# A change to a kernel

A Trainium2 kernel in raw Bass. Each change is traced through the code before it is run; then its result is given, and at the end why.

## The inputs

From the reference program:

~~~python
D_MODEL = 1024
BATCH = 1
SEQ = 256
DEPTH = 2
D_MIX = D_MODEL
D_RG = D_MIX // 2
RG_BLOCKS = 8
RG_BLOCK_W = D_RG // RG_BLOCKS
CONV_W = 4
RG_C = 8.0
GLA_HEADS = 4
GLA_VD = D_MIX - D_RG
GLA_KD = GLA_VD // 2
GLA_DK = GLA_KD // GLA_HEADS
GLA_DV = GLA_VD // GLA_HEADS
GLA_RANK = 16
GLA_TAU = 16.0
GLA_CHUNK = 64
D_IN = 2 * D_RG + 2 * GLA_KD + 2 * GLA_VD + GLA_RANK
D_FF = 2816
N_EXPERTS = 8
TOP_K = 2
N_DENSE = (DEPTH + 1) // 2
N_MOE = DEPTH // 2
EPS = 1e-6
CHUNK = 64
Q_BLOCK = 128
MLA_HEADS = 8
Q_LORA = 384
KV_LORA = 256
QK_NOPE = 64
QK_ROPE = 32
V_HEAD = 64
ROPE_THETA = 10000.0
MLSTM_HEADS = 8
MLSTM_HEAD_DIM = 64
MLSTM_W = MLSTM_HEADS * MLSTM_HEAD_DIM
MLSTM_CONV = 4
FFN_CONV = 3
MLA_W = MLA_HEADS * V_HEAD
IN_SIZES = (Q_LORA, KV_LORA, QK_ROPE,
            MLSTM_W, MLSTM_W, MLSTM_W, MLSTM_W,
            MLSTM_HEADS, MLSTM_HEADS,
            D_MODEL, D_MODEL)
IN_COLS = sum(IN_SIZES)
_drawn_inputs = setup_inputs
def setup_inputs(seed=0):
    out = dict(first_inputs(seed))
    for name, value in second_inputs(seed + 1).items():
        if name != "x":
            out[name + "_2"] = value
    return out
def setup_inputs(seed=0):
    import zlib
    import numpy as np
    out = dict(_drawn_inputs(seed))
    spreads = {}
    factors = {'rg_conv_b': 4.186,
     'rg_ba': 8.0,
     'rg_bx': 8.0,
     'gla_bg': 3.702,
     'gla_norm_g': 3.716,
     'norm_mix_w_2': 8.0,
     'q_norm_w_2': 8.0,
     'kv_norm_w_2': 8.0,
     'mlstm_conv_b_2': 64.0,
     'mlstm_head_norm_w_2': 8.0,
     'norm_ffn_w_2': 5.994,
     'ffn_conv_b_2': 6.382,
     'final_norm_w_2': 8.128}
    for name, (base, spread) in spreads.items():
        noise = np.random.default_rng([zlib.crc32(name.encode()), seed]).standard_normal(out[name].shape)
        drawn = base * np.exp(spread * noise) if base else spread * noise
        out[name] = __import__('jax').numpy.asarray(drawn.astype(out[name].dtype))
    for name, factor in factors.items():
        out[name] = (out[name] * factor).astype(out[name].dtype)
    return out
~~~

## The kernel

This version passes the check below. Parts that the changes do not touch are left out, as marked.

~~~python
import itertools
from collections import Counter
from contextlib import ExitStack
import numpy as np
import concourse.bass as bass
from concourse import mybir
F32 = mybir.dt.float32
F32R = mybir.dt.float32r
I32 = mybir.dt.int32
U32 = mybir.dt.uint32
ALU = mybir.AluOpType
ACT = mybir.ActivationFunctionType
AX_X = mybir.AxisListType.X
P = 128
T = 256
TB = T // P
# ... lines 17 to 20 left out
EXPERTS = 8
# ... lines 22 to 42 left out
C_ONES, C_IDENT, C_PAIR, C_GLA, C_CAUSAL, C_CHUNKMASK, C_SWAP, C_RESET, C_LT, C_INV, C_RANK = (
    0, 256, 384, 512, 640, 1024, 1408, 1536, 1792, 1856, 1857)
C_COLS = 1985
# ... lines 46 to 60 left out
ri_psum rope_ready scores_psum silu_done sp_exp states_sb stored u_ready units_used up_done v_sb
# ... lines 62 to 65 left out
moe_spread moe_added dn_down moe_y moe_y_low routing_psum logits_sb dn_psum z_up mla_sb half_used down_part rows_hi later_in small_zero final_x final_scale out_sb_high norm_mean2
# ... lines 67 to 97 left out
def constants():
# ... lines 99 to 115 left out
    c[:, C_LT:C_LT + 64] = j < e
# ... lines 117 to 160 left out
def two_blocks(nc, d, out):
# ... lines 162 to 169 left out
    with ctx:
# ... lines 171 to 183 left out
        const = sb("const", [P, C_COLS])
# ... lines 185 to 188 left out
        router = sb("router", [P, KB, EXPERTS])
# ... lines 190 to 193 left out
        small = sb("small", [P, 256])
# ... lines 195 to 199 left out
        bank = [ctx.enter_context(nc.psum_tensor(f"bank{i}", [P, 512], F32)) for i in range(8)]
        def region(start, cols):
            return arena[:, start:start + cols]
        ones = const[:, C_ONES:C_ONES + P]
        ident = const[:, C_IDENT:C_IDENT + P]
# ... lines 205 to 228 left out
        M1 = {n: region(*v) for n, v in dict(
# ... lines 230 to 235 left out
        ROPE = {n: region(8192 + T * i, T) for i, n in enumerate(("posf", "ang", "turns", "cosa", "flag"))}
        M2 = {n: region(*v) for n, v in dict(
# ... lines 238 to 243 left out
        MF = {n: region(*v) for n, v in dict(
# ... lines 245 to 259 left out
        MS = {n: region(*v) for n, v in dict(hid=(13312, 512)).items()}
# ... lines 261 to 275 left out
        MD = {n: region(*v) for n, v in dict(
            hidden=(6144, 2048), act=(8192, 1024), gates_t=(9216, 256), gbc=(9472, 2048)).items()}
        two_diag = [region(2560 + T * i, T).rearrange("p (b t) -> p b t", b=TB) for i in range(2)]
        sum_cols = region(14336, KB * 32).rearrange("p (k c) -> p k c", k=KB)
# ... lines 280 to 284 left out
        hidden = region(2560, 512).rearrange("p (i t) -> p i t", i=2)
        def grow(name):
            return gate_rows[:, GATE_ROWS.index(name), :]
        c_rows = region(4608, P)
        X_TOKENS, PARAM_ROWS = region(7168, TB * DM), region(6144, 8 * P)
# ... lines 290 to 301 left out
        def param_loads():
            rows_in = PARAM_ROWS.rearrange("p (k f) -> p k f", k=8)
            first = [(c_rows[0:KB, :], d["c"][0].rearrange("(r f) -> r f", f=P)),
                     (c_rows[KB:2 * KB, :], d["c_2"][0].rearrange("(r f) -> r f", f=P)),
                     (const[:, 0:C_PAIR], d["const_table"][:, 0:C_PAIR])]
# ... lines 307 to 330 left out
            later = [(const[:, C_PAIR:], d["const_table"][:, C_PAIR:]),
                     (rope_sin[:, :].bitcast(I32), d["positions_2"].to_broadcast([P, T]))]
            later.append((router[:, :, :], rows(d["router_w"][0])))
            for li in range(2):
                later.append((wg2[:, li, :], d["gla_wg2"][li]))
                for n in range(2):
                    later.append((gate_b[:, li, n:n + 1],
                                  d["mlstm_gate_b_2"][li, 8 * n:8 * n + 8].unsqueeze(1)))
# ... lines 339 to 350 left out
        def _(sp):
# ... lines 352 to 431 left out
            for tb in range(TB):
                sp.wait_ge(s["out_sb"], tb + 1)
                sp.wait_ge(s["out_sb_high"], tb + 1)
                sp.dma_start(out[0, tb * P:(tb + 1) * P, :], region(2560 + tb * DM, DM)).then_inc(s["stored"], 16)
# ... lines 436 to 453 left out
        def _(pe):
            got = Counter()
            fills = Counter()
            owed = []
            def need(name, n=1):
                got[name] += n
                pe.wait_ge(s[name], got[name])
# ... lines 461 to 464 left out
            def mm(out, lhsT, rhs, start=True, stop=True, inc=None, shared=False):
                ins = nc.tensor.matmul(out, lhsT, rhs, start=start, stop=stop, skip_group_check=shared)
                if inc is not None:
                    ins.then_inc(s[inc], 1)
                elif owed:
                    ins.then_inc(s["units_used"], owed.pop())
                return ins
# ... lines 472 to 542 left out
            def norm_sum():
                fill(1)
                sq = region(0, KB * T).rearrange("p (k t) -> p k t", k=KB)
# ... lines 546 to 550 left out
            def two_norm_sums():
                fill(1)
                ready = dict(TWO_NORM_STEPS)
                for kb in range(KB):
                    if kb in ready:
                        need("norm_sq")
                    for tb in range(TB):
                        mm(bank[1][:, tb * 32:tb * 32 + 32], region(kb * T + tb * P, P), sum_cols[:, kb, :],
# ... lines 559 to 575 left out
            def keep_busy(count, b=6):
                fill(b, readers=0)
                for _ in range(count):
                    mm(bank[b][:, 0:C_PAIR], ones, const[:, 0:C_PAIR])
# ... lines 580 to 744 left out
            def mixer2(li):
# ... lines 746 to 762 left out
                mm(bank[1][:, 0:T], const[:, C_SWAP:C_SWAP + P], M2["kr"], inc="rot_psum")
# ... lines 764 to 799 left out
                mm(bank[3][:, :], const[:, C_SWAP:C_SWAP + P], M2["qr"], inc="rot_psum")
# ... lines 801 to 917 left out
                def head_sum(half, b):
                    need("headsq_sb")
                    fill(b)
                    mm(bank[b][:, :], const[:, C_PAIR:C_PAIR + P], M2["hsq"][:, half * 512:(half + 1) * 512],
# ... lines 922 to 985 left out
                    mm(out, w_hi2[:, cols], hidden_hi[:, n, :], start=(first and k % 2 == 0), stop=False, shared=True)
                    mm(out, low[:, fb2, cols], hidden_hi[:, n, :], start=False, stop=False, shared=True)
                    done = ("down_part" if k % 2 else None) if last else "down_done" if k == KB - 1 else None
                    mm(out, w_hi2[:, cols], hidden_low[:, n, :], start=False, stop=last, shared=True, inc=done)
            def ffn(kind, li, f0, beside=None):
                for b in range(8):
                    fill(b, readers=b // 4)
                for f in range(FFN_FB + 1):
                    if f < FFN_FB:
                        c, fb2 = divmod(f, 2)
                        keys = [(kind + n, li, c) for n in "13"]
                        if fb2 == 0:
                            need("split_lo", 2)
                        if f >= 2:
                            pe.wait_ge(s["g_ready"], f0 + f - 1)
                        up_split(c, [plan[k][0] for k in keys], fb2, 2 * (f % 2), first=(f == 0))
                        if fb2 == 1:
                            owed.append(2)
                    if f >= 1:
                        c, fb2 = divmod(f - 1, 2)
                        if f == FFN_FB and beside:
                            beside()
                        pe.wait_ge(s["down_lo"], f0 + f)
                        down_split(plan[(kind + "2", li, c)][0], fb2, (f - 1) % 2,
                                   (down_hi_ffn if kind == "w" else down_hi_conv)[(f - 1) % 2], f == 1, f == FFN_FB)
                        if fb2 == 1:
                            owed.append(1)
            def moe_route():
                for b in range(8):
                    fill(b, readers=0)
                fill(0)
# ... lines 1017 to 1023 stand in the diff
                for tb in range(TB):
                    for half in range(2):
                        for k in range(4):
                            ins = nc.tensor.transpose(bank[2 + 2 * tb + half][:, k * P:(k + 1) * P],
                                                      h[:, 4 * half + k, tb * P:(tb + 1) * P], ident)
                        ins.then_inc(s["htok_psum"], 1)
                need("logits_sb")
                fill(1)
                upto = const[:, C_CAUSAL:C_CAUSAL + P]
                m0, m1 = small[:, 96:104], small[:, 104:112]
                mm(bank[1][:, 0:8], upto, m0)
                mm(bank[1][:, 8:16], ones, m0, stop=False)
                mm(bank[1][:, 8:16], upto, m1, start=False)
                mm(bank[1][:, 16:24], ones, m0, stop=False)
                mm(bank[1][:, 16:24], ones, m1, start=False, inc="routing_psum")
                need("htok_sb", 5)
                for b in range(8):
                    fill(b, readers=0)
                gather(0, 0, 6)
                gather(0, 1, 4)
                need("route_ready")
            def gather(e, half, b0):
                pe.wait_ge(s["moe_picked"], e + 2)
                if e:
                    pe.wait_ge(s["moe_spread_t"], e)
                    if half:
                        pe.wait_ge(s["moe_hx_lo"], 2 * e + 2)
                for k in range(4):
                    out = bank[b0 + k // 2][:, (k % 2) * T:(k % 2 + 1) * T].rearrange("p (x q) -> p x q", x=2)
                    cols = slice((4 * half + k) * P, (4 * half + k + 1) * P)
                    for tb in range(TB):
                        mm(out, htok_hi[:, tb, cols], picks[:, :, tb, :], start=(tb == 0), stop=False)
# ... lines 1056 to 1174 left out
            def moe_dense():
                PAIR_BLOCKS = 2 * FFN_FB
                pe.sem_inc(s["dn_down"], 1)
# ... lines 1178 to 1215 left out
                def expert(pair, i, first=False, last=False):
# ... lines 1217 to 1221 left out
                    if i:
                        pe.wait_ge(s["dn_down"], pair * PAIR_BLOCKS + (PAIR_BLOCKS + 1))
                        while owed:
                            pe.sem_inc(s["units_used"], owed.pop())
# ... lines 1226 to 1230 left out
            def moe():
# ... lines 1232 to 1239 left out
                got["ada_done"] += 1
# ... lines 1241 to 1274 left out
            sq = region(0, KB * T).rearrange("p (k t) -> p k t", k=KB)
# ... lines 1276 to 1290 left out
        def _(act):
            got = Counter()
            chain = Counter()
            def need(name, n=1):
                got[name] += n
                act.wait_ge(s[name], got[name])
            def settle(ins):
                chain["act"] += 1
                ins.then_inc(act_chain, 1)
                act.wait_ge(act_chain, chain["act"])
            def tell(ins, name, *banks):
                settle(ins)
                if name:
                    act.sem_inc(s[name], 1)
                for b in banks:
                    act.sem_inc(bank_free[b], 1)
            def func(out, in_, f, **kw):
                return nc.scalar.activation(out, in_, f, **kw)
            def start():
# ... lines 1310 to 1317 left out
                for g in range(4):
# ... lines 1319 to 1321 left out
                    act.sem_inc(s["x_ready"], 2)
# ... lines 1323 to 1344 left out
            def rope():
# ... lines 1346 to 1348 left out
                act.sem_inc(s["rope_ready"], 1)
# ... lines 1350 to 1366 left out
            def squares():
                for j in range(KB // 2):
                    need("x_ready", 2)
                    func(region(j * 2 * T, 2 * T), x[:, 2 * j:2 * j + 2, :].rearrange("p k t -> p (k t)"),
                         ACT.Square).then_inc(s["norm_sq"], 1)
            def root():
                need("norm_sum")
                tell(func(region(2304, T), bank[1][:, 0:T], ACT.Sqrt, scale=1.0 / DM, bias=EPS), "norm_std", 1)
# ... lines 1375 to 1392 left out
            def two_norms(mixer):
                high(mixer[0])
                for k, n in TWO_NORM_STEPS:
                    need("x_ready", n)
                    func(region(k * T, n * T), x[:, k:k + n, :].rearrange("p k t -> p (k t)"),
# ... lines 1398 to 1404 left out
            def mixer1(li):
# ... lines 1406 to 1428 left out
                tell(func(small[:, 4:8], small[:, 4:8], ACT.Ln, bias=1.0), "sp_exp")
# ... lines 1430 to 1438 left out
                for tb in range(TB):
                    settle(func(M1["vt"][:, tb * 512:(tb + 1) * 512], bank[6 + tb][:, :], ACT.Copy))
                    act.sem_inc(bank_free[6 + tb], 1)
                act.sem_inc(s["v_sb"], 1)
# ... lines 1443 to 1487 left out
            def mixer2(li):
# ... lines 1489 to 1496 left out
                tell(func(M2["csq"], region(0, 1280), ACT.Square), "cq_sq")
# ... lines 1498 to 1555 left out
                def beside_attention(step):
                    if step == 0:
                        token_values(1)
                    elif step < 6 or step == 7:
                        unit = min(step, 6) - 1
                        used(beside[unit + 1])
                        tell(func(region(unit * 512, 512), bank[6][:, :], ACT.Copy), None, 6)
# ... lines 1563 to 1595 left out
                tell(func(M2["hsq"][:, 512:1024], M2["hm"][:, 512:1024], ACT.Square), "headsq_sb")
                tell(func(M2["gm2"], M2["gm2"], ACT.Sigmoid), "gm_sb")
                head_std(1, 2)
            def conv_last_tap(li, v, qk, g, b):
                used((("qm", "km")[g // 2], li, g % 2))
                for i in range(2):
                    b8 = 2 * g + i
                    ins = func(qk[:, b8, :], bank[b][:, i * T:(i + 1) * T], ACT.Identity,
                               scale=v[:, PACK2["conv_w"] + 24 + b8:PACK2["conv_w"] + 25 + b8],
                               bias=v[:, PACK2["conv_b"] + b8:PACK2["conv_b"] + b8 + 1])
                tell(ins, "conv_last")
            def ffn(f0):
                for f in range(FFN_FB):
                    down_rows_high("w", 0, f, f0)
                    act.wait_ge(s["up_done"], f0 + f + 1)
                    if f >= 2:
                        act.wait_ge(s["g_ready"], f0 + f - 1)
                    func(MF["act"][:, (f % 2) * T:(f % 2 + 1) * T], bank[2 * (f % 2)][:, 0:T], ACT.Silu)\
                        .then_inc(s["silu_done"], 1)
                    hidden_high(f, f0)
                    if f % 2 == 0:
                        split_high("w", 0, f // 2 + 1)
            def moe_high(n):
                slot, count, _ = plan[("moe", n // N_UNITS, n % N_UNITS)]
                act.wait_ge(slot_full[slot], 16 * count)
                if n >= MOE_HI:
                    act.wait_ge(s["units_used"], MOE0 + n - MOE_HI + 1)
                func(moe_w_hi[n % MOE_HI], ring[:, slot, :], ACT.Copy).then_inc(s["moe_hi"], 1)
            def moe_route():
                for n in range(2):
                    moe_high(n)
                for b in range(4):
# ... lines 1628 to 1634 stand in the diff
            def moe_dense():
                for j in range(4):
                    need("dn_psum")
                    func(MD["gbc"][:, j * 512:(j + 1) * 512], bank[2 + j][:, :], ACT.Copy)\
                        .then_inc(s["gbc_ready"], 1)
                for idx in range(EXPERTS * FFN_FB):
                    act.wait_ge(s["dn_psum"], 4 + idx + 1)
                    if idx >= 4:
                        act.wait_ge(s["moe_hid"], idx + 1)
                    i = idx % 4
                    func(MD["act"][:, i * T:(i + 1) * T], bank[(idx % (2 * FFN_FB)) % 4][:, 0:T], ACT.Silu)\
                        .then_inc(s["moe_silu"], 1)
                act.sem_inc(s["moe_hi"], EXPERTS * N_UNITS - 3)
            def moe_gathered():
                def gathered(e, half, b0):
                    act.wait_ge(s["moe_hx_psum"], e + half + 1)
                    for b in range(2):
                        kb = slice(4 * half + 2 * b, 4 * half + 2 * b + 2)
                        pair = bank[b0 + b][:, :].rearrange("p (k x q) -> p k x q", k=2, x=2)
                        for i in range(2):
                            ins = func(hx_hi[hx_place(e + i)][:, kb, :], pair[:, :, i, :], ACT.Copy)
                        ins.then_inc(s["moe_hx_hi"], 1)
                def prepared(e):
                    act.wait_ge(s["moe_prep"], e + 1)
                    func(small[:, 140 + e:141 + e], bank[6][:, 2 * P:2 * P + 1], ACT.Copy)
                    func(spread_t[e % 2], bank[6][:, 0:T], ACT.Copy)\
                        .then_inc(s["moe_spread_t"], 1)
                def high_turned(q):
                    width = chunk_blocks(q % MOE_CHUNKS) * P
                    act.wait_ge(s["moe_turned"], q + 1)
                    func(ht_hi[q % 2][:, 0:width], bank[2 * (q % 2)][:, 0:width], ACT.Copy)\
# ... lines 1666 to 1753 left out
            for j in range(KB // 2):
                need("x_ready", 2)
                func(region(j * 2 * T, 2 * T), x[:, 2 * j:2 * j + 2, :].rearrange("p k t -> p (k t)"),
# ... lines 1757 to 1764 left out
            for tb in range(TB):
                func(region(2560 + tb * DM + 512, 512), bank[2 * tb + 1][:, :], ACT.Copy,
                     scale=small[:, TB + tb:TB + tb + 1]).then_inc(s["out_sb_high"], 1)
        @block.vector
        def _(dve):
            got = Counter()
            chain = Counter()
            def need(name, n=1):
                got[name] += n
                dve.wait_ge(s[name], got[name])
            def settle(ins):
                chain["dve"] += 1
                ins.then_inc(dve_chain, 1)
                dve.wait_ge(dve_chain, chain["dve"])
            def tell(ins, name, *banks):
                settle(ins)
                if name:
                    dve.sem_inc(s[name], 1)
                for b in banks:
                    dve.sem_inc(bank_free[b], 1)
            def tt(out, a, b, op):
                return nc.vector.tensor_tensor(out, a, b, op)
            def ts(out, a, s1, op0, s2=None, op1=None):
                if op1 is None:
                    return nc.vector.tensor_scalar(out, a, s1, None, op0)
                return nc.vector.tensor_scalar(out, a, s1, s2, op0, op1)
            def stt(out, a, sc, b, op0, op1):
                return nc.vector.scalar_tensor_tensor(out, a, sc, b, op0, op1)
            def ada_piece(n):
# ... lines 1794 to 1797 left out
                if kb == 0:
                    ins = ts(ada_acc[:, j, :], ada_in[:, slot, :], scalar, ALU.mult)
                else:
                    dve.wait_ge(s["ada_used"], n)
                    ins = stt(ada_acc[:, j, :], ada_in[:, slot, :], scalar, ada_acc[:, j, :], ALU.mult, ALU.add)
                ins.then_inc(s["ada_used"], 1)
            def ada_finish(layer, part=ADA_SLOTS):
                dve.wait_ge(s["ada_used"], layer * ADA_PER_LAYER + part * KB)
                dve.sem_inc(s["ada_done"], 1)
# ... lines 1807 to 1810 left out
            def modulation(layer, c0, c1, b):
# ... lines 1812 to 1814 left out
                ins = tt(mod[:, c0:c1], bank[b][:, c0:c1], v[:, c0:c1], ALU.add)
                tell(ins, None, b)
                for part, name in enumerate(("norm_mix", "norm_ffn")):
                    scales = slice((3 * part + 1) * KB, (3 * part + 2) * KB)
                    if c0 <= scales.start and scales.stop <= c1:
                        settle(stt(scale_a[:, part, :], mod[:, scales], 1.0, v[:, pack[name]:pack[name] + KB],
                                   ALU.add, ALU.mult))
            def split_low(kind, li, chunk, units=(0, 1)):
                if chunk < CHUNKS:
                    for w in units:
                        need("split_hi")
                        slot = plan[(kind + "13"[w], li, chunk)][0]
                        tt(w_low[:, slot, :], ring[:, slot, :],
                           w_hi[(2 * chunk + w) % 4].bitcast(F32), ALU.subtract).then_inc(s["split_lo"], 1)
            def used(key):
                dve.wait_ge(s["units_used"], plan[key][2] + 1)
            def low(key):
                slot, hi, halves = split_parts(key)
                for cols in halves:
                    need("split_hi")
                    tt(w_low[:, slot, cols], ring[:, slot, cols], hi[:, cols].bitcast(F32), ALU.subtract)\
                        .then_inc(s["split_lo"], 1)
            def split_down(kind, li, f, f0):
                dve.wait_ge(s["down_hi"], f0 + f + 1)
                tt(hidden_low[:, f % 2, :], hidden[:, f % 2, :], hidden_hi[:, f % 2, :].bitcast(F32), ALU.subtract)\
                    .then_inc(s["down_lo"], 1)
            def down_rows_low(kind, li, f, f0):
# ... lines 1842 to 1845 left out
                tt(w_low[:, slot, rows_of], ring[:, slot, rows_of], hi[:, :].bitcast(F32), ALU.subtract)
            def split_h(norms, hi, c0):
                for kb in range(KB):
                    dve.wait_ge(s["h_ready"], norms * KB + kb + 1)
                    stt(h_low[:, kb, :], h[:, kb, :], mod[:, c0 + kb:c0 + kb + 1], hi[:, kb, :].bitcast(F32),
                        ALU.add, ALU.subtract).then_inc(s["h_lo"], 1)
            def norm(scale, out, inc, columns=None, mixer=()):
# ... lines 1853 to 1855 left out
                settle(nc.vector.reciprocal(region(2048, T), region(2304, T)))
# ... lines 1857 to 1859 left out
            def two_norms(first, second):
# ... lines 1861 to 1866 left out
                for tb in range(TB):
                    ts(two_diag[1][:, tb, :], ident, two_small(2)[:, tb:tb + 1], ALU.mult)
# ... lines 1869 to 1871 left out
                for tb in range(TB):
                    ins = ts(two_diag[0][:, tb, :], ident, two_small(3)[:, tb:tb + 1], ALU.mult)
# ... lines 1874 to 1882 left out
                dve.sem_inc(bank_free[2], 1)
# ... lines 1884 to 1887 left out
            def start():
                nc.vector.memset(small[:, 0:1], 0.0).then_inc(s["small_zero"], 1)
                need("c_act")
                for n in range(KB):
                    ada_piece(n)
                    if n == KB - 3:
                        need("norm_std")
                        nc.vector.reciprocal(region(2048, T), region(2304, T))
                dve.wait_ge(s["ada_used"], KB)
                dve.sem_inc(s["ada_done"], 1)
# ... lines 1898 to 1901 left out
            def scaled(scale, out, inc):
                for kb in range(KB):
                    stt(out[:, kb, :], x[:, kb, :], scale[:, kb:kb + 1], region(2048, T), ALU.mult, ALU.mult)\
                        .then_inc(s[inc], 1)
            def rope():
                posf, ang, turns, cosa, flag = (ROPE[n] for n in ("posf", "ang", "turns", "cosa", "flag"))
                settle(nc.vector.tensor_copy(posf, rope_sin[:, :].bitcast(I32)))
                settle(ts(ang, posf, const[:, C_INV:C_INV + 1], ALU.mult))
                settle(ts(turns, ang, float(1.0 / (2.0 * np.pi)), ALU.mult, ROUND_MAGIC, ALU.add))
                settle(ts(turns, turns, ROUND_MAGIC, ALU.subtract))
                settle(stt(ang, turns, -TWO_PI_HI, ang, ALU.mult, ALU.add))
                settle(stt(ang, turns, -TWO_PI_LO, ang, ALU.mult, ALU.add))
                settle(ts(cosa, ang, float(np.pi / 2), ALU.add))
                settle(ts(flag, cosa, float(np.pi), ALU.is_gt))
                settle(stt(cosa, flag, float(-2.0 * np.pi), cosa, ALU.mult, ALU.add))
                tell(ts(cosa, cosa, 3.1415925, ALU.min, -3.1415925, ALU.max), "ang")
                tell(ts(ang, ang, 3.1415925, ALU.min, -3.1415925, ALU.max), "ang")
            def mixer1(li):
# ... lines 1920 to 1927 left out
                if li:
                    gain = v[:, PACK1["final"]:PACK1["final"] + KB].unsqueeze(2).to_broadcast([P, KB, 16])
# ... lines 1930 to 1933 left out
                for g in range(2):
                    need("conv1")
                    used(("rgx", li, g))
                    for lag in (1, 2, 3):
                        for i in range(2):
                            b4 = 2 * g + i
                            ins = stt(u[:, b4, lag:T], bank[g][:, i * T:(i + 1) * T - lag],
                                      col("conv_w", (3 - lag) * 4 + b4), u[:, b4, lag:T], ALU.mult, ALU.add)
                        settle(ins)
                    dve.sem_inc(bank_free[g], 1)
                    low((("q", "k")[g], li, 0))
                dve.sem_inc(s["u_ready"], 1)
# ... lines 1946 to 1950 left out
                for b2 in range(2):
                    ins = ts(fx[:, b2 * T:(b2 + 1) * T], bank[4][:, b2 * T:(b2 + 1) * T], col("bg", b2), ALU.add)
# ... lines 1953 to 1957 left out
                settle(stt(M1["lf"], fx, 0.0, M1["lf"], ALU.min, ALU.subtract))
                settle(ts(M1["lf"], M1["lf"], 1.0 / 16.0, ALU.mult))
                if li == 0:
                    need("later_in", 16 * len(LATER_LOADS))
                for b2 in range(2):
                    ins = nc.vector.tensor_tensor_scan(M1["bb"][:, b2 * T:(b2 + 1) * T],
                                                       const[:, C_RESET:C_RESET + T],
                                                       M1["lf"][:, b2 * T:(b2 + 1) * T], 0.0, ALU.mult, ALU.add)
# ... lines 1966 to 1968 left out
                tt(view("qloc"), bb, bb[:, :, GLA_CHUNK // 2 - 1:GLA_CHUNK // 2].to_broadcast([P, 8, GLA_CHUNK]),
                   ALU.subtract)
                tell(stt(view("kend"), bb, -1.0, bb[:, :, GLA_CHUNK - 1:].to_broadcast([P, 8, GLA_CHUNK]),
                         ALU.mult, ALU.add), "b_ready")
                low(("gate", li, 0))
                need("sp_exp")
                settle(ts(small[:, 0:4], lam, -1.0, ALU.mult, 0.0, ALU.max))
                settle(tt(small[:, 0:4], small[:, 0:4], small[:, 4:8], ALU.add))
                ts(small[:, 8:12], small[:, 0:4], -8.0, ALU.mult)
                tell(ts(small[:, 12:16], small[:, 0:4], 8.0, ALU.mult), "rgchain_v")
# ... lines 1979 to 1989 left out
                for half, b in enumerate((7, 0)):
                    need("scores_psum")
                    mask = const[:, C_GLA:C_GLA + P].bitcast(U32).unsqueeze(1).to_broadcast([P, 4, P])
# ... lines 1993 to 1996 left out
                for n, b in enumerate((1, 2, 3)):
                    need("heads_psum")
                    for pair in range(2):
                        for hh in range(2):
# ... lines 2001 to 2004 left out
                            else:
                                ins = stt(st[r, n, pair, :], st[r, n - 1, pair, :],
                                          small[r, 16 + pair * 4 + n:17 + pair * 4 + n], upd, ALU.mult, ALU.add)
                    tell(ins, None, b)
                dve.sem_inc(s["states_sb"], 1)
                need("rgchain_m")
                settle(stt(M1["mu"], M1["rr"], 1.0, M1["mu"], ALU.add, ALU.mult))
                tell(ts(M1["mu"], M1["mu"], 1e-30, ALU.max), "rgchain_v")
# ... lines 2013 to 2018 left out
                for b4 in range(4):
                    sl = slice(b4 * T, (b4 + 1) * T)
                    ins = nc.vector.tensor_tensor_scan(M1["mu"][:, sl], M1["aa"][:, sl], M1["u"][:, sl], 0.0,
                                                       ALU.mult, ALU.add)
# ... lines 2023 to 2056 left out
            def residual(banks, gate_col, name, beside=None):
                for j, b in enumerate(banks):
# ... lines 2059 to 2061 left out
                    for i in range(2):
                        k = 2 * j + i
                        ins = stt(x[:, k, :], bank[b][:, i * T:(i + 1) * T], mod[:, gate_col + k:gate_col + k + 1],
                                  x[:, k, :], ALU.mult, ALU.add)
                    settle(ins)
                    dve.sem_inc(bank_free[b], 1)
                    dve.sem_inc(s["x_ready"], 2)
            def mixer2(li):
# ... lines 2070 to 2087 left out
                settle(ts(grow("fb"), bank[4][0:8, T:2 * T], gate_b[:, li, 1:2], ALU.add))
# ... lines 2089 to 2091 left out
                settle(stt(grow("lf"), grow("fb"), 0.0, grow("lf"), ALU.min, ALU.subtract))
                one8 = const[0:8, C_ONES:C_ONES + T]
                settle(nc.vector.tensor_tensor_scan(grow("b"), one8, grow("lf"), 0.0, ALU.mult, ALU.add))
                tell(stt(grow("a"), bank[4][0:8, 0:T], gate_b[:, li, 0:1], grow("b"), ALU.add, ALU.subtract), None, 4)
                settle(nc.vector.tensor_tensor_scan(grow("m"), one8, grow("a"), 0.0, ALU.mult, ALU.max))
                tell(tt(grow("mm"), grow("b"), grow("m"), ALU.add), "m_rows")
# ... lines 2098 to 2116 left out
                tell(tt(M2["kro"], M2["kro"], M2["kr"], ALU.add), "rot_sb")
# ... lines 2118 to 2127 left out
                tell(tt(M2["qro"], M2["qro"], M2["qr"], ALU.add), "rot_sb")
# ... lines 2129 to 2132 left out
                def masked(head):
# ... lines 2134 to 2139 left out
                    tell(stt(M2["prob"][:, o:o + 384], bank[b][:, 0:384], QK_SCALE,
                             const[:, C_CHUNKMASK:C_CHUNKMASK + 384], ALU.mult, ALU.add), None, b)
                    for qb in range(TB):
                        c0, n = (o, P) if qb == 0 else (o + P, T)
                        ins = nc.vector.tensor_reduce(small[:, c + 4 + qb:c + 5 + qb], M2["prob"][:, c0:c0 + n],
                                                      AX_X, ALU.max)
                    settle(ins)
                    tell(ts(small[:, c:c + 2], small[:, c + 4:c + 6], -1.0, ALU.mult), "att_max")
                def normalised(head):
# ... lines 2149 to 2152 left out
                    ts(M2["prob"][:, o:o + P], M2["prob"][:, o:o + P], small[:, c + 6:c + 7], ALU.mult)
                    tell(ts(M2["prob"][:, o + P:o + 384], M2["prob"][:, o + P:o + 384], small[:, c + 7:c + 8],
# ... lines 2155 to 2177 left out
                def log_weights(head):
# ... lines 2179 to 2181 left out
                    ts(wm[:, 0:T], bank[b][:, 0:T], small[:, 112 + head:113 + head], ALU.subtract, 0.0, ALU.max)
                    tell(ts(wm[:, T:384], bank[b][:, P:T], small[:, 120 + head:121 + head], ALU.subtract,
                            0.0, ALU.max), "w_arg", b)
                def weights(head):
# ... lines 2186 to 2190 left out
                    settle(tt(wm, wm, const[:, C_CAUSAL:C_CAUSAL + 384], ALU.mult))
# ... lines 2192 to 2239 left out
                for j, b in enumerate((6, 3, 4, 2)):
# ... lines 2241 to 2243 left out
                    settle(tt(h[:, 2 * j:2 * j + 2, :].rearrange("p k t -> p (k t)"), M2["gm2"][:, sl],
                              M2["brt"][:, sl], ALU.add))
                    dve.sem_inc(s["ycat_ready"], 2)
# ... lines 2247 to 2249 left out
                    ada_finish(3, 2)
                modulation(2 + li, 4 * KB, 5 * KB, 6)
            def conv_taps(v, qk, g, b):
                need("conv_last")
                for lag in (1, 2, 3):
                    for i in range(2):
                        b8 = 2 * g + i
                        ins = stt(qk[:, b8, lag:T], bank[b][:, i * T:(i + 1) * T - lag],
                                  v[:, PACK2["conv_w"] + (3 - lag) * 8 + b8:PACK2["conv_w"] + (3 - lag) * 8 + b8 + 1],
                                  qk[:, b8, lag:T], ALU.mult, ALU.add)
                    settle(ins)
                dve.sem_inc(s["conv2"], 1)
                dve.sem_inc(bank_free[b], 1)
            def ffn(f0, ada_layer):
                pieces = iter(range(ada_layer * ADA_PER_LAYER, (ada_layer + 1) * ADA_PER_LAYER))
                for f in range(FFN_FB):
                    down_rows_low("w", 0, f, f0)
                    dve.wait_ge(s["silu_done"], f0 + f + 1)
                    if f >= 2:
                        dve.wait_ge(s["down_done"], f0 + f - 1)
                    tt(hidden[:, f % 2, :], MF["act"][:, (f % 2) * T:(f % 2 + 1) * T],
                       bank[2 * (f % 2) + 1][:, 0:T], ALU.mult).then_inc(s["g_ready"], 1)
                    split_down("w", 0, f, f0)
                    if f % 2 == 0:
                        split_low("w", 0, f // 2 + 1)
                    for n in range(ADA_AT[f]):
                        ada_piece(next(pieces))
                    if f == FFN_FB - 2:
                        ada_finish(ada_layer)
                low(("rgx", 1, 0))
                residual((4, 5, 6, 7), 40, "down_part")
# ... lines 2281 to 2304 stand in the diff
                    ins = tt(htok_low[:, b // 2, cols], bank[2 + b][:, :], htok_hi[:, b // 2, cols].bitcast(F32),
                             ALU.subtract)
                ins.then_inc(s["htok_sb"], 1)
                need("routing_psum")
                settle(nc.vector.tensor_copy(small[:, 112:136], bank[1][:, 0:24]))
                dve.sem_inc(bank_free[1], 1)
                pick(0)
# ... lines 2312 to 2318 stand in the diff
                settle(nc.vector.reciprocal(small[:, 90:92], small[:, 88:90]))
                for tb in range(TB):
                    g = small[:, 64 + 8 * tb:72 + 8 * tb]
                    ins = ts(g, g, small[:, 90 + tb:91 + tb], ALU.mult)
                tell(ins, "gates_sb")
            def pick(e):
                if e >= 2:
                    dve.wait_ge(s["moe_prep"], e - 1)
                for tb in range(TB):
                    k = tb * 8 + e
                    ins = ts(picks[:, e % 2, tb, :], const[:, C_RANK:C_RANK + P], small[:, 112 + k:113 + k],
# ... lines 2330 to 2335 stand in the diff
                with dve.Else():
                    moe_gathered()
            def moe_gathered():
                def gathered(e, half, b0):
                    for b in range(2):
                        dve.wait_ge(s["moe_hx_hi"], 2 * (e + half) + b + 1)
                        kb = slice(4 * half + 2 * b, 4 * half + 2 * b + 2)
                        pair = bank[b0 + b][:, :].rearrange("p (k x q) -> p k x q", k=2, x=2)
                        for i in range(2):
                            high = hx_hi[hx_place(e + i)][:, kb, :].bitcast(F32)
                            ins = tt(hx_low[hx_place(e + i)][:, kb, :], pair[:, :, i, :], high, ALU.subtract)
                        ins.then_inc(s["moe_hx_lo"], 1)
                def low(n):
                    slot = (MOE_SLOT + n) % RING
                    dve.wait_ge(s["moe_hi"], n + 1)
                    tt(w_low[:, slot, :], ring[:, slot, :], moe_w_hi[n % MOE_HI].bitcast(F32), ALU.subtract)\
                        .then_inc(s["moe_lo"], 1)
                def low_turned(q):
                    width = chunk_blocks(q % MOE_CHUNKS) * P
                    dve.wait_ge(s["moe_ht_hi"], q + 1)
                    tt(ht_low[q % 2][:, 0:width], bank[2 * (q % 2)][:, 0:width],
                       ht_hi[q % 2][:, 0:width].bitcast(F32), ALU.subtract).then_inc(s["moe_ht_lo"], 1)
                def add(e, pairs):
                    last = e == EXPERTS - 1
                    for j in pairs:
                        dve.wait_ge(s["moe_spread"], 4 * e + j + 1)
                        b = (LAST_SPREAD_BANKS if last else SPREAD_BANKS)[j]
                        for k in (2 * j, 2 * j + 1):
                            ins = stt(x[:, k, :], bank[b][:, (k % 2) * T:(k % 2 + 1) * T],
                                      mod[:, 40 + k:41 + k], x[:, k, :], ALU.mult, ALU.add)
                            if last:
# ... lines 2367 to 2376 stand in the diff
                        n = e * N_UNITS + i
                        q = e * MOE_CHUNKS + c
                        if n + 2 < EXPERTS * N_UNITS:
                            low(n + 2)
                        if w == "w2":
                            if part == 0 and c < MOE_CHUNKS - 1:
                                low_turned(q + 1)
                            if c == MOE_CHUNKS - 1:
                                for half in range(2):
                                    dve.wait_ge(s["moe_y"], 2 * e + half + 1)
                                    high = y_hi[:, half * 512:(half + 1) * 512].bitcast(F32)
                                    stt(y_low[half][:, :], bank[4 + half][:, :], small[:, 140 + e:141 + e],
                                        high, ALU.mult, ALU.subtract).then_inc(s["moe_y_low"], 1)
                            if part == 1 and c in (0, 3):
                                ada_piece(next(pieces))
                                if c == 3 and e == EXPERTS - 1:
                                    ada_finish(2)
                            continue
                        if w == "w3" and part == (c < MOE_CHUNKS - 1):
                            width = chunk_blocks(c) * P
                            dve.wait_ge(s["moe_silu"], q + 1)
                            tt(MS["hid"][:, 0:width], MS["hid"][:, 0:width], bank[2 * (q % 2) + 1][:, 0:width],
                               ALU.mult).then_inc(s["moe_hid"], 1)
                        if c == 1 and part == 0 and w == "w3":
                            low_turned(q - 1)
                        if c == 0 and w == "w3" and e >= 1:
                            add(e - 1, (0, 1) if part == 0 else (2, 3))
                        if e % 2 and e + 1 < EXPERTS and w == "w3":
                            if c == 2 and part == 1:
                                pick(e + 1)
                            if c == 4 and part == 0:
                                pick(e + 2)
                            if c == 4 and part == 1:
                                gathered(e + 1, 0, 6)
                            if c == MOE_CHUNKS - 1:
# ... lines 2412 to 2417 stand in the diff
                dve.sem_inc(s["moe_hid"], 4)
                pieces = iter(range(2 * ADA_PER_LAYER + KB, 3 * ADA_PER_LAYER))
                done = [0]
                for e in range(EXPERTS):
                    for n in itertools.islice(pieces, 2):
                        ada_piece(n)
                    for c in range(MOE_CHUNKS):
                        for j in range(chunk_blocks(c)):
                            idx = e * FFN_FB + c * 4 + j
                            act_j = MD["act"][:, (idx % 4) * T:(idx % 4 + 1) * T]
                            dve.wait_ge(s["moe_silu"], idx + 1)
                            tt(act_j, act_j, MD["gbc"][:, e * T:(e + 1) * T], ALU.mult).then_inc(s["gated"], 1)
                            dve.wait_ge(s["gated"], idx + 1)
                            if len(done) >= 3:
                                dve.wait_ge(s["dn_down"], done[-2] + 1)
                            i = (c % 2) * 4 + j
                            tt(MD["hidden"][:, i * T:(i + 1) * T], act_j,
                               bank[(idx % (2 * FFN_FB)) % 4][:, T:2 * T], ALU.mult).then_inc(s["moe_hid"], 1)
                        done.append(done[-1] + chunk_blocks(c))
                ada_finish(2)
                dve.wait_ge(s["dn_down"], EXPERTS * FFN_FB + 1)
                for k in range(KB):
                    ins = stt(x[:, k, :], bank[4 + k // 2][:, (k % 2) * T:(k % 2 + 1) * T], mod[:, 40 + k:41 + k],
                              x[:, k, :], ALU.mult, ALU.add)
                    ins.then_inc(s["x_ready"], 1)
            def conv_ffn(li, f0):
                t1, t2 = vcol[:, 4 + 2 * li, :], vcol[:, 5 + 2 * li, :]
                c0 = f0 - F0["conv0"]
                def taps(f):
                    dve.wait_ge(s["conv_a"], c0 + f + 1)
                    for lag in (1, 2):
                        for w in range(2):
                            i = 2 * (f % 2) + w
                            blk = (2 - lag) * 2 * FFN_FB + w * FFN_FB + f
                            ins = stt(MF["cv"][:, i * T + lag:(i + 1) * T], bank[i][:, 0:T - lag],
                                      t1[:, blk:blk + 1], MF["cv"][:, i * T + lag:(i + 1) * T],
                                      ALU.mult, ALU.add)
# ... lines 2455 to 2472 left out
                dve.sem_inc(s["down_done"], 1)
# ... lines 2474 to 2506 left out
            for tb in range(TB):
                ts(region(2560 + tb * DM, 512), bank[2 * tb][:, :], small[:, TB + tb:TB + tb + 1], ALU.mult)\
# ... lines 2509 to 2522 left out
~~~

## The check

Each version is built for the chip and then run in the instruction-level simulator with its race detector on. The run must end, and the outputs must be finite and agree with the reference within bounds. A version can fail by a data race, a semaphore race, a deadlock, NaN or inf, wrong values, a read of memory that it has not written, or a refusal by the build. The simulator fills memory that was never written with NaN and refuses most reads of bytes that still belong to an earlier tile.

## Change 1, to the kernel above

~~~diff
--- before.py
+++ after.py
@@ -1017,7 +1017,8 @@
                 for kb in range(KB):
                     need("h_ready")
                     for tb in range(TB):
-                        mm(bank[0][:, tb * 8:tb * 8 + 8], h[:, kb, tb * P:(tb + 1) * P], router[:, kb, :],
+                        mm(bank[0][:, tb * 64:tb * 64 + 64].rearrange("p (r e) -> p r e", r=8),
+                           h[:, kb, tb * P:(tb + 1) * P], router[:, kb, :].unsqueeze(1).to_broadcast([P, 8, 8]),
                            start=(kb == 0 and tb == 0), stop=(kb == KB - 1), shared=True,
                            inc="routing_psum" if tb and kb == KB - 1 else None)
                 assert not owed
@@ -1628,7 +1629,7 @@
                     need("htok_psum")
                     func(htok_hi[:, b // 2, (b % 2) * 512:(b % 2 + 1) * 512], bank[2 + b][:, :], ACT.Copy)\
                         .then_inc(s["htok_sb"], 1)
-                need("logits_sb")
+                need("logits_sb", 2)
                 tell(func(small[:, 48:64], small[:, 48:64], ACT.Exp), "sp_exp")
                 moe_high(2)
                 need("route_ready")
@@ -2281,24 +2282,23 @@
                 dve.sem_inc(s["down_done"], 1)
             def moe_route():
                 need("routing_psum")
-                L = small[:, 32:48]
-                tell(nc.vector.tensor_copy(L, bank[0][:, 0:16]), None, 0)
-                ltm = const[:, C_LT:C_LT + 64].rearrange("p (e j) -> p e j", e=8)
-                for tb in range(TB):
-                    l = small[:, 32 + 8 * tb:40 + 8 * tb]
-                    lj = l.unsqueeze(1).to_broadcast([P, 8, 8])
-                    le = l.unsqueeze(2).to_broadcast([P, 8, 8])
-                    gt = small[:, 128:192].rearrange("p (e j) -> p e j", e=8)
-                    eq = small[:, 192:256].rearrange("p (e j) -> p e j", e=8)
-                    tt(gt, lj, le, ALU.is_gt)
-                    settle(tt(eq, lj, le, ALU.is_equal))
-                    settle(tt(eq, eq, ltm, ALU.mult))
-                    settle(tt(gt, gt, eq, ALU.add))
-                    settle(nc.vector.tensor_reduce(small[:, 80:88], gt, AX_X, ALU.add))
-                    settle(ts(small[:, 96 + 8 * tb:104 + 8 * tb], small[:, 80:88], 1.5, ALU.is_lt))
-                    settle(nc.vector.tensor_reduce(small[:, 88:89], l, AX_X, ALU.max))
-                    settle(ts(small[:, 48 + 8 * tb:56 + 8 * tb], l, small[:, 88:89], ALU.subtract))
-                dve.sem_inc(s["logits_sb"], 1)
+                L = small[:, 32:48].rearrange("p (b e) -> p b e", b=TB)
+                copies = bank[0][:, 0:128].rearrange("p (b r e) -> p b r e", b=TB, r=8)
+                tell(nc.vector.tensor_copy(L, copies[:, :, 0, :]), None, 0)
+                all_pairs = [P, TB, 8, 8]
+                ltm = const[:, C_LT:C_LT + 64].rearrange("p (e j) -> p e j", e=8).unsqueeze(1).to_broadcast(all_pairs)
+                lj, le = L.unsqueeze(2).to_broadcast(all_pairs), L.unsqueeze(3).to_broadcast(all_pairs)
+                gt, eq = (region(13312 + 128 * i, 128).rearrange("p (b e j) -> p b e j", b=TB, e=8) for i in range(2))
+                tt(gt, lj, le, ALU.is_gt)
+                settle(tt(eq, lj, le, ALU.is_equal))
+                settle(tt(eq, eq, ltm, ALU.mult))
+                settle(tt(gt, gt, eq, ALU.add))
+                above = small[:, 176:192]
+                settle(nc.vector.tensor_reduce(above.rearrange("p (b e) -> p b e", b=TB), gt, AX_X, ALU.add))
+                tell(ts(small[:, 96:112], above, 1.5, ALU.is_lt), "logits_sb")
+                settle(nc.vector.tensor_reduce(small[:, 88:90], L, AX_X, ALU.max))
+                tell(tt(small[:, 48:64].rearrange("p (b e) -> p b e", b=TB), L,
+                        small[:, 88:90].unsqueeze(2).to_broadcast([P, TB, 8]), ALU.subtract), "logits_sb")
                 need("htok_sb", 4)
                 for b in range(4):
                     cols = slice((b % 2) * 512, (b % 2 + 1) * 512)
@@ -2312,7 +2312,8 @@
                 pick(1)
                 settle(nc.vector.tensor_reduce(small[:, 92:93], small[:, 128:136], AX_X, ALU.max))
                 tell(nc.vector.tensor_copy(route[0:1, 0:1], small[0:1, 92:93]), "route_ready")
-                need("sp_exp")
+            def gates():
+                dve.wait_ge(s["sp_exp"], got["sp_exp"])
                 settle(tt(small[:, 64:80], small[:, 96:112], small[:, 48:64], ALU.mult))
                 settle(nc.vector.tensor_reduce(small[:, 88:90], small[:, 64:80].rearrange("p (b e) -> p b e", b=2),
                                                AX_X, ALU.add))
@@ -2330,6 +2331,8 @@
                              ALU.is_equal, small[:, 96 + k:97 + k], ALU.mult)
                 ins.then_inc(s["moe_picked"], 1)
             def moe():
+                got["sp_exp"] += 1
+                settled = chain["dve"]
                 most = dve.value_load(route[0:1, 0:1])
                 with dve.If(most > P):
                     moe_dense()
@@ -2367,10 +2370,11 @@
                                 ins.then_inc(s["x_ready"], 1)
                         if not last:
                             ins.then_inc(s["moe_added"], 1)
-                low(0)
                 gathered(0, 0, 6)
                 gathered(0, 1, 4)
+                low(0)
                 low(1)
+                gates()
                 pieces = late_pieces[1]
                 for e in range(EXPERTS):
                     for i, (w, c, part) in enumerate(EXPERT_UNITS):
@@ -2412,6 +2416,7 @@
                                 gathered(e + 1, 1, 6)
                 add(EXPERTS - 1, range(4))
             def moe_dense():
+                gates()
                 need("routing_psum")
                 nc.vector.tensor_copy(MD["gates_t"][0:8, :], bank[1][0:8, 0:T]).then_inc(s["gates_sb"], 1)
                 need("gbc_ready", 4)
~~~

### Trace

1. The hunks in order.
- PE `moe_route`: router matmul output grows from `bank[0]` columns 0..15 to 0..127. `router` is broadcast over 8 repeats.
- ACT `moe_route`: `need("logits_sb", 2)` instead of 1.
- DVE `moe_route`: both token blocks in one pass. `gt`/`eq` move to `region(13312..13567)`, counts to `small[:, 176:192]`, and `logits_sb` rises twice.
- DVE: the gate arithmetic moves out of `moe_route` into `gates()`, with `dve.wait_ge(s["sp_exp"], got["sp_exp"])`.
- DVE `moe()`: `got["sp_exp"] += 1` and `settled = chain["dve"]` added.
- DVE `moe_gathered`: `low(0)` moves after the two `gathered` calls; `gates()` follows `low(1)`.
- DVE `moe_dense`: `gates()` added first.

2. Router matmul. For tb=0 the output is columns 0..63, for tb=1 64..127, both in bank 0, 512 bytes of its 2 KiB. Does the second block lose its sum when only `kb == 0 and tb == 0` starts? The Trainium skill's PSUM page says a starting matmul clears the bits of the whole bank, so tb=1's first matmul overwrites and later ones add. The columns are disjoint. Each output view holds 8 by 8 = 64 contiguous columns, and the moving operand `[P, 8, 8]` repeats 8 router columns by a zero step. Shapes agree, and no accumulation is disturbed.

3. DVE reads of the logits. `copies[:, :, 0, :]` picks columns 0..7 and 64..71, giving 2 by 8 elements for `L`, `small[:, 32:48]`. It has one PSUM input, and `tell(..., None, 0)` settles it before freeing bank 0. Block values land as before: block 0 in 32:40, block 1 in 40:48.

4. The rank pass. `lj` varies over j, `le` over e, and both are `[P, 2, 8, 8]`: three free dimensions. `gt` is 128 columns at 13312, `eq` at 13440. `tt(gt, ...)` has no settle of its own; does the later add see it? It is followed by two settled instructions on the engine before `tt(gt, gt, eq, ALU.add)`, and the add's predecessors are waited for by `dve_chain`; the Vector queue is strict FIFO, so the pair does not suggest an earlier finish of `eq`. The reduction over j gives 16 counts in `small[:, 176:192]`, then `is_lt 1.5` writes 96..111. `MS["hid"]` shares 13312; its writer comes in the expert stage, behind `route_ready` for ACT. Other tenants of those columns are declared in lines left out, so no claim about them is made.

5. `logits_sb`. First increment follows the settled mask write to 96:112; PE's `need("logits_sb")` wants 1 and reads exactly m0 = 96:104 and m1 = 104:112. Second increment follows the settled write of 48:64; ACT wants 2 and runs Exp on 48:64. Both increments come from DVE in order, so each threshold means one thing. `small[:, 88:90]` takes two maxima and is broadcast over 8. This handoff closes.

6. Exp handoff. ACT's `tell(func(small[:, 48:64], ...), "sp_exp")` is unchanged. Formerly `need("sp_exp")` did count and wait together. Now `moe()` counts once before the branches, and `gates()` waits at that count without adding. Both branches therefore carry the same `sp_exp` threshold, which is correct for whichever runs.

7. The settle counter across the branches. `settle` is:
`chain["dve"] += 1`, `ins.then_inc(dve_chain, 1)`, `dve.wait_ge(dve_chain, chain["dve"])`.
The Python counter advances whenever code is emitted; the semaphore advances only when the instruction executes. Is the counter put back between the two arms of the If? Let C be its value on entering `moe()`; `settled` records C.
`gates()` contains settle for the multiply, settle for the reduction, settle for the reciprocal, and `tell(ins, "gates_sb")`, which settles too: 4 increments.
The If arm is emitted first: `moe_dense()` calls `gates()`, with waits at C+1, C+2, C+3, C+4. The counter is then C+4.
The printed lines after it are `with dve.Else():` and `moe_gathered()`, adjacent to the hunk. No line assigns `chain["dve"] = settled`. The hunk runs 6 old lines to 8 new, and the next hunk's offset (2367 to 2370) agrees that nothing else was added between. `settled` is not read in any printed line.

8. Following the Else arm, most <= 128. Emitted waits in its `gates()` are C+5, C+6, C+7, C+8. At run time the If arm's four instructions are skipped, so `dve_chain` stands at C on arrival. The multiply raises it to C+1, and DVE then waits for C+5. The incrementers are DVE's own later instructions behind that wait; `then_inc(dve_chain` is printed only in DVE's `settle`. DVE stops for ever.

9. Following the If arm, most > 128. Its waits C+1..C+4 are met. The Else arm is skipped, leaving the semaphore at C+4 while the counter is C+8. The next settle emitted after `moe()` waits for C+9 with the semaphore at C+5. That path hangs as well, so the data-dependent choice does not matter.

10. Did the previous code avoid this? The printed `moe_gathered` and `moe_dense` bodies use only `then_inc` on named semaphores and `need`, with no settle; the four settles sat in `moe_route`, outside the branch. So the counter was equal on both arms, and the move is what introduces the mismatch.

11. Reordered `low(0)`. `gathered(0, 0, 6)` waits on `moe_hx_hi` 1 and 2, fed by ACT from PE's `gather(0, 0, 6)`; that gather needs `htok_sb` and `moe_picked`, issued by DVE earlier in `moe_route`. No printed wait there needs `moe_lo`. `low(0)` needs `moe_hi` 1, raised by ACT's `moe_high(0)` before the branch. The reorder raises no cycle in the printed lines.

12. Weighing. The routing rewrite holds on the printed lines, with the arena columns' earlier tenants unseen. The settle mismatch is certain on either arm and every schedule: DVE waits on a count nothing can supply. The expected first failure is a hang in the MoE stage, at the first settle of `gates()` on the gathered arm, or at the first settle after the dense arm.

Verdict before the run: it deadlocks (chance of passing: 4 in 100).

### Result

The version deadlocked.

~~~text
DeadlockException: Deadlock detected!
simulate(): machine quiescent with 47 timeline(s) still parked — deadlock:
  core 0 I-1256: parked on SemWait { wait: SyncWait { sync_type: semaphore, id: 107, ant_name: Some("ada_used"), wait_mode: sem_ge_imm, wait_value: Some(57), wait_reg: None }, receive_overhead_ns: 8 }
  core 0 I-19683: parked on SemWait { wait: SyncWait { sync_type: semaphore, id: 175, ant_name: Some("units_used"), wait_mode: sem_ge_imm, wait_value: Some(66), wait_reg: None }, receive_overhead_ns: 8 }
  core 0 I-24206: parked on SemWait { wait: SyncWait { sync_type: semaphore, id: 255, ant_name: Some("dve_chain"), wait_mode: sem_ge_imm, wait_value: Some(124), wait_reg: None }, receive_overhead_ns: 7 }
  core 0 I-282: parked on SemWait { wait: SyncWait { sync_type: semaphore, id: 175, ant_name: Some("units_used"), wait_mode: sem_ge_imm, wait_value: Some(66), wait_reg: None }, receive_overhead_ns: 0 }
[cut]
~~~

## Trying a fix

Step 7 found this fault: `settled` is saved but never restored before `dve.Else()`. The message's `dve_chain` wait for 124 fits step 8's first settle in `gates()`; the cut list's `ada_used` and `units_used` waits are likely downstream. The repair must restore the counter between the arms.

~~~diff
--- before.py
+++ after.py
@@ -2337,4 +2337,5 @@
                 with dve.If(most > P):
                     moe_dense()
+                chain["dve"] = settled
                 with dve.Else():
                     moe_gathered()
~~~

Both arms now emit their four settles from the same starting count, C+1 to C+4, and code after the branch starts from C+4 whichever arm ran. The assignment emits no instruction, so the `If` and `Else` stay adjacent. What remains is a second fault hidden behind the hang: a race on the arena columns from 13312, on the `small` columns, or on the later `gates_sb` in lines left out. These look less likely than a pass. Chance of passing: 90 in 100.

The patched version passed the check.

The pass confirms that the restored counter ends the hang on the arm that the inputs took and in the code after it. It does not name that arm, so the other is unproven, and the patched version was not run on a chip. The patch cures the fault: it adds no wait and gives up no part of the change.

## Why change 1 failed

Where only `settle` raises a chain semaphore, a wait on its counter can be met only if each increment counted at emission is also executed, so both arms of a runtime branch that hold settles must start from one count. The rule comes from the code of `settle`. Before the change the four settles stood in `moe_route`, outside the branch, where they ran on either path. A chip would hang too (not run): the Trainium skill's page on debugging hangs lists unsatisfiable semaphore waits as a cause.

The trace in hindsight. Steps 7 and 8 decided it, and they hold.

Step 10 is false where it says the bodies "use only `then_inc` on named semaphores and `need`": `moe_gathered` uses `dve.wait_ge`, and `moe_dense` also uses `dve.sem_inc(s["moe_hid"], 4)`. Its conclusion, that no settle stands in them, holds for the printed lines. Step 11 is also false where it has DVE issue `htok_sb`: PE waits with `need("htok_sb", 5)`, and four of those five increments come from ACT's `moe_route`; only the last is DVE's. Its conclusion, that no cycle shows in the printed lines, does not depend on this.

The printed message does not name the arm, but its `dve_chain` wait for 124 fits step 8's first settle in `gates()`, not the hang that step 9 gives for the dense path. The other tenants of the arena columns at 13312, which step 4 left open, rested on left-out lines; the patched version keeps those accesses and passes in the simulator.

To carry over. When code that counts semaphore increments at emission stands in one or both arms of a runtime branch, check that each arm is emitted from the counter's entry value and that the count used after the branch matches what the semaphore holds whichever arm ran.
